# A change to a kernel

A Trainium2 kernel in raw Bass. Each change is traced through the code before it is run; then its result is given, and at the end why.

## The inputs

From the reference program:

~~~python
D_MODEL = 1024
BATCH = 1
SEQ = 1024
DEPTH = 1
GRID_W = 64
CTX_LEN = 256
D_MIX = D_MODEL
D_MLSTM = D_MIX // 2
D_CONV = D_MIX - D_MLSTM
M_HEADS = 4
V_DIM = D_MLSTM // M_HEADS
QK_DIM = V_DIM // 2
D_QK = M_HEADS * QK_DIM
N_GATES = 4 * M_HEADS
CHUNK = 128
CONV_WIDTH = 31
N_EXPERTS = 64
TOP_K = 8
D_EXPERT = D_MODEL // 4
D_SHARED = D_EXPERT
ROUTE_SCALE = 2.5
EXPERT_BLOCK = 128
EPS = 1e-6
IN_SPLITS = (D_QK, 2 * D_QK, 2 * D_QK + D_MLSTM, 2 * D_QK + 2 * D_MLSTM,
             2 * D_QK + 2 * D_MLSTM + N_GATES, 2 * D_QK + 2 * D_MLSTM + N_GATES + D_CONV)
D_IN = 2 * D_QK + 2 * D_MLSTM + N_GATES + 2 * D_CONV
CHUNK_2 = 64
LEFT_CHUNKS = 8
BAND = LEFT_CHUNKS + 1
ATTN_HEADS = 8
HEAD_DIM = 64
D_ATTN = ATTN_HEADS * HEAD_DIM
MAX_REL = 256
REL_FUTURE = CHUNK_2 - 1
N_REL = REL_FUTURE + MAX_REL + 1
D_SSM = D_MODEL // 2
SSM_GROUP = 16
SSM_GROUPS = D_SSM // SSM_GROUP
SSM_STATE = 64
STEP_MIN = 0.001
STEP_MAX = 0.1
N_BRANCH = 2
N_GROUPS = 4
TOP_K_2 = 2
def setup_inputs(seed=0):
    out = dict(first_inputs(seed))
    for name, value in second_inputs(seed + 1).items():
        if name != "x":
            out[name + "_2"] = value
    return out
def setup_inputs(seed=0):
    import zlib
    import numpy as np
    out = dict(_drawn_inputs(seed))
    spreads = {}
    factors = {'conv_ln_b': 2.819,
     'mix_norm_gain_2': 3.657,
     'b_gate_2': 8.0,
     'q_gain_2': 8.0,
     'k_gain_2': 5.985,
     'rel_bias_2': 5.44,
     'ssm_lambda_re_2': 64.0,
     'ssm_log_step_2': 18.887,
     'ssm_b_re_2': 31.728,
     'ssm_b_im_2': 24.624,
     'ssm_c_re_2': 28.848,
     'ssm_c_im_2': 24.952,
     'b_glu_2': 23.275,
     'group_bias_2': 46.705,
     'expert_bias_2': 33.413,
     'ssm_lambda_im_2': 6.289,
     'ffn_norm_gain_2': 4.721}
    for name, (base, spread) in spreads.items():
        noise = np.random.default_rng([zlib.crc32(name.encode()), seed]).standard_normal(out[name].shape)
        drawn = base * np.exp(spread * noise) if base else spread * noise
        out[name] = jnp.asarray(drawn.astype(out[name].dtype))
    for name, factor in factors.items():
        out[name] = (out[name] * factor).astype(out[name].dtype)
    return out
~~~

## The kernel

This version passes the check below. Parts that the changes do not touch are left out, as marked.

~~~python
import math
from contextlib import ExitStack
import concourse.bass as bass
from concourse import mybir
F32 = mybir.dt.float32
F32R = mybir.dt.float32r
I32 = mybir.dt.int32
ACT = mybir.ActivationFunctionType
ALU = mybir.AluOpType
AX_X = mybir.AxisListType.X
P = 128
D = 1024
# ... lines 13 to 24 left out
D_CONV = 512
C_GB = C_GA + D_CONV
KC = D_CONV // P
# ... lines 28 to 32 left out
NCOL = STEPS * 2 * H1
# ... lines 34 to 48 left out
def setup(nc, A, out):
# ... lines 50 to 52 left out
    s.psum = nc.alloc_psum_tensor("psum", [P, 8 * 512], F32)
    s.bank = [s.psum[:, i * 512:(i + 1) * 512] for i in range(8)]
# ... lines 55 to 60 left out
    s.convw = sb("convw", [P, TAPS * KC])
# ... lines 62 to 182 left out
def stage_condition(s):
    nc, A = s.nc, s.A
    with nc.sbuf_tensor("v1", [P, P], F32) as v1, nc.sbuf_tensor("v2", [18, P], F32) as v2, \
            nc.sbuf_tensor("v3", [TAPS * KC, P], F32) as v3, \
# ... lines 187 to 197 left out
        with nc.Block() as block:
# ... lines 199 to 223 left out
            def _(pe):
# ... lines 225 to 228 left out
                pe.transpose(s.bank[0][:, 256:256 + TAPS * KC], v3[:, :],
                             s.ident[0:TAPS * KC, 0:TAPS * KC]).then_inc(vecs_turned, 1)
# ... lines 231 to 277 left out
            def _(dve):
# ... lines 279 to 281 left out
                c.then(dve.tensor_copy(s.convw[:, :], s.bank[0][:, 256:256 + TAPS * KC]))
# ... lines 283 to 392 left out
def stage_project(s):
# ... lines 394 to 398 left out
    for kind, _, _ in plan:
# ... lines 400 to 404 left out
    with nc.sbuf_tensor("b_gt", [P, 2, N_GT], F32) as b_gt:
# ... lines 406 to 413 left out
        with nc.Block() as block, nc.sbuf_tensor("w_gt", [P, KD, N_GT], F32) as w_gt, \
# ... lines 415 to 471 left out
            def _(dve):
# ... lines 473 to 476 left out
                def taps(count):
                    nonlocal taps_done
                    for _ in range(min(count, TAPS * (n_sig // 2) - taps_done)):
                        m, tap = divmod(taps_done, TAPS)
                        w = s.convw[:, tap * KC + m:tap * KC + m + 1]
# ... lines 482 to 683 left out
    s.first_norm = FirstNorm(s)
def mixer_inputs(s):
    nc = s.nc
    sb = lambda name, shape: s.mixer.enter_context(nc.sbuf_tensor(name, shape, F32))
    s.first_norm.stage(s.mixer_weights.load_first)
    s.gates = sb("gates", [P, STEPS, N_GT])
    s.qkT = sb("qkT", [P, 4, T + CTX])
    s.k_tok = sb("k_tok", [P, STEPS, D_QK])
    s.v_aug = sb("v_aug", [P, STEPS, H1, DV + 1])
    s.sig_o = s.x[:, NT // 2:NT, :].rearrange("p t (a n) -> p (t a) n", a=2)
    s.upad, s.y = sb("upad", [P, ROWS, GRID + 2 * PAD]), sb("conv_y", [P, KC, T])
    s.E, s.EM, s.MX, s.EI, s.EN, s.WS, s.EA = (sb(n, [P, STEPS, 2, H1]) for n in ("E", "EM", "MX", "EI", "EN", "WS", "EA"))
    s.M = sb("M", [P, STEPS + 1, 2, H1])
    s.NMT = sb("NMT", [NCOL, P])
    s.hs = sb("hs", [P, NT * H1])
    s.second_sum = nc.dram_tensor("moe1_second", (T, D), F32, kind="Internal").ap()
    stage_project(s)
def stage_mlstm(s):
    nc = s.nc
    pairs = [(j, d, k) for j in range(STEPS) for d in range(2) for k in range(H1 // 2)]
    P0 = NC * H1
    PS = (STEPS - 1) * H1
    NV = len(pairs) - P0
    W = DV + 1
    s.h = s.x[:, 0:NT // 2, :].rearrange("p t (a n) -> p (t a) n", a=2)
    tile_of = lambda j, d: bwd_tile(j) if d else fwd_tile(j)
    finished = lambda j: [t for t in range(NT) if max(t + NC, STEPS - 1 - t) == j]
    N, INVERT, SCALE = 512, 0, 2 * KC + 4
    sqy = s.hT[:, 0:KC, :]
    s.rstd_y = s.hcT.rearrange("p k c -> p (k c)")[:, 1024:1024 + T]
    halves = [(n, m) for n in range(2) for m in range(KC)]
    piece = lambda i: s.rstd_y[:, i * P:(i + 1) * P]
    lanes = lambda i: slice(i * DK, (i + 1) * DK)
    with ExitStack() as stack:
        sb = lambda n, shape: stack.enter_context(nc.sbuf_tensor(n, shape, F32))
        neg_mask, decay, pt = sb("neg_mask", [P, 2, P]), sb("decay", [P, 2, H1, P]), sb("pt", [P, 2, 2, P])
        wv, state, inter, hsum = (sb(n, [P, 2, 2, W]) for n in ("wv", "c_state", "inter", "hsum"))
        dn, EA2 = sb("dn", [P, 2, 2, 2]), sb("EA2", [P, STEPS, 2, H1 // 2])
        of_head, of_group, group_of = sb("of_head", [NCOL, H1]), sb("of_group", [NCOL, 2 * STEPS]), sb("group_of", [NCOL, 2 * STEPS])
        NM_high, NM_low = (sb(f"NM_{n}", [NCOL, P]) for n in ("high", "low"))
        NM4 = [sb(f"NM4_{n}", [NCOL, H1, P]) for n in ("high", "low")]
        R = lambda ap: ap.bitcast(F32R)
        masks_set, maxima_set, maxima_done, masked, exp_ready = (sem(s, f"m_{x}") for x in ("masks_set", "maxima_set", "maxima_done", "masked", "exp_ready"))
        scores_done, pt_ready, wv_ready, local_done, state_moved = (sem(s, f"m_{x}") for x in ("scores_done", "pt_ready", "wv_ready", "local_done", "state_moved"))
        num_done, inter_ready, combined = (sem(s, f"m_{x}") for x in ("num_done", "inter_ready", "combined"))
        mean_done, centred, squared, var_done, var_read = (sem(s, f"y_{x}") for x in ("mean_done", "centred", "squared", "var_done", "var_read"))
        y_inv, y_root, y_done, out_done = (sem(s, f"y_{x}") for x in ("inv", "root", "done", "out_done"))
        sq = sb("m_sq", [P, P])
        zeros, zeros_set, zeros_stored = sb("zeros", [P, 512]), sem(s, "m_zeros_set"), sem(s, "m_zeros_stored")
        both = lambda first: s.psum[:, first * 512:(first + 2) * 512].rearrange("p (i n) -> p i n", i=2)
        out_banks = lambda v: 2 + 2 * (v % 2)
        with nc.Block() as block:
            @block.sync
            def _(sp):
                sp.wait_ge(zeros_set, 1)
                for i in range(2 * NT):
                    t, a = divmod(i, 2)
                    sp.dma_start(s.second_sum[t * P:(t + 1) * P, a * 512:(a + 1) * 512], zeros[:, :]).then_inc(zeros_stored, 16)
                sp.wait_ge(zeros_stored, 16 * 2 * NT)
            @block.gpsimd
            def _(pool):
                c = s.pool_c
                pool.memset(zeros[:, :], 0.0).then_inc(zeros_set, 1)
                for p, (j, d, k) in enumerate(pairs[:PS]):
                    if p == 2:
                        c.link(pool, pool.memset(neg_mask[:, :, :], 0.0))
                        pool.affine_select(out=neg_mask[:, 0, :], in_=neg_mask[:, 0, :], compare_op=ALU.is_ge, fill=NEG,
                                           base=0, pattern=[[1, P]], channel_multiplier=-1).then_inc(masks_set, 1)
                        pool.affine_select(out=neg_mask[:, 1, :], in_=neg_mask[:, 1, :], compare_op=ALU.is_ge, fill=NEG,
                                           base=0, pattern=[[-1, P]], channel_multiplier=1).then_inc(masks_set, 1)
                    if p >= 2:
                        pool.wait_ge(local_done, p - 1)
                    for i in range(2):
                        h = 2 * k + i
                        pool.tensor_scalar(wv[:, p % 2, i, :], s.v_aug[:, tile_of(j, d), h, :], s.WS[:, j, d, h:h + 1],
                                           None, ALU.mult).then_inc(wv_ready, 1)
            @block.tensor
            def _(pe):
                def maxima(g):
                    for i in range(2):
# ... lines 764 to 769 stand in the diff
                    for i in range(2):
                        last = pe.matmul(s.bank[i][:, 0:P], s.qkT[lanes(i), 2 + k, t0:t0 + P], s.qkT[lanes(i), k, t0:t0 + P],
                                         start=True, stop=True)
                    last.then_inc(scores_done, 1)
                for n, m in halves:
                    last = pe.matmul(s.bank[2 + n][:, :], s.ones[:, :], s.y[:, m, n * N:(n + 1) * N], start=(m == 0), stop=(m == KC - 1))
                    if m == KC - 1:
                        last.then_inc(mean_done, 1)
                for p, (j, d, k) in enumerate(pairs):
                    v = p - P0
                    if v in (-4, -3):
                        n = v + 4
                        for m in range(KC):
                            pe.wait_ge(squared, n * KC + m + 1)
                            last = pe.matmul(s.bank[4 + n][:, :], s.ones[:, :], sqy[:, m, n * N:(n + 1) * N], start=(m == 0), stop=(m == KC - 1))
                        last.then_inc(var_done, 1)
                    if v == 0:
                        pe.wait_ge(centred, 2 * KC)
                    if v == 1:
                        pe.wait_ge(var_read, 2)
                    if v == -1:
                        pe.wait_ge(maxima_set, 1)
                        maxima(0)
                        scores(0)
                    if v >= 0:
                        t0, bank = tile_of(j, d) * P, out_banks(v)
                        if v >= 2:
                            pe.wait_ge(combined, v - 1)
                        pe.wait_ge(state_moved, p - H1 + 1)
# ... lines 799 to 804 stand in the diff
                        for i in range(2):
                            last = pe.matmul(s.bank[bank + i][:, 0:W], pt[:, v % 2, i, :], s.v_aug[:, tile_of(j, d), 2 * k + i, :],
                                             start=True, stop=True)
                        last.then_inc(num_done, 1)
                        if v % 2 == 0 and v + 2 < NV:
                            pe.wait_ge(masked, v // 2 + 1)
                            maxima(v // 2 + 1)
                    if p < PS:
                        pe.wait_ge(wv_ready, 2 * (p + 1))
                        if p >= 1:
                            pe.wait_ge(state_moved, p)
                        for i in range(2):
                            h = 2 * k + i
                            last = pe.matmul(s.bank[7][lanes(i), 0:W], s.k_tok[:, tile_of(j, d), h * DK:(h + 1) * DK],
                                             wv[:, p % 2, i, :], start=True, stop=True)
                        last.then_inc(local_done, 1)
            @block.scalar
            def _(act):
                def exps(g):
                    j, d, _ = pairs[P0 + 2 * g]
                    act.wait_ge(masked, g + 1)
                    for h in range(H1):
                        one = decay[:, g % 2, h, :]
                        act.activation(one, one, ACT.Exp, bias=s.E[:, j, d, h:h + 1]).then_inc(exp_ready, 1)
                def square(t, h):
                    s.act_c.then(act.activation(sq[:, :], s.h[:, t, h * DV:(h + 1) * DV], ACT.Square, accum_out=s.hs[:, t * H1 + h:t * H1 + h + 1]))
                for i, (n, m) in enumerate(halves):
                    act.wait_ge(centred, i + 1)
                    act.activation(sqy[:, m, n * N:(n + 1) * N], s.y[:, m, n * N:(n + 1) * N], ACT.Square).then_inc(squared, 1)
                exps(0)
                for v in range(NV):
                    j, d, k = pairs[P0 + v]
                    if v % 2 == 1 and v + 1 < NV:
                        exps(v // 2 + 1)
                    act.wait_ge(num_done, v + 1)
                    if v >= 2:
                        act.wait_ge(combined, v - 1)
                    for i in range(2):
                        h = 2 * k + i
                        act.activation(inter[:, v % 2, i, :], s.bank[out_banks(v) + i][:, 256:256 + W], ACT.Copy,
                                       scale=s.EI[:, j, d, h:h + 1]).then_inc(inter_ready, 1)
                    ended = [(t, h) for t in finished(j - 1) for h in range(H1)]
                    r = v % H1
                    for t, h in ended[2 * r:2 * r + 2]:
                        act.wait_ge(state_moved, H1 * j)
                        s.act_c.wait(act)
                        square(t, h)
                    if v == SCALE - 2:
                        act.wait_ge(y_inv, 2 * KC)
                        act.activation(s.rstd_y, s.rstd_y, ACT.Sqrt).then_inc(y_root, 1)
                act.wait_ge(out_done, 1)
                for t in finished(STEPS - 1):
                    for h in range(H1):
                        s.act_c.wait(act)
                        square(t, h)
                s.act_c.wait(act)
            @block.vector
            def _(dve):
                c = s.dve_c
                heads = lambda i: s.EA[lanes(i), :, :, :].rearrange("p j d (k i) -> p (j d k) i", i=2)[:, :, i]
                unit = s.ident[0:NCOL, 0:NCOL]
                c.then(dve.memset(state[:, :, :, :], 0.0))
                for i in range(2):
                    c.then(dve.tensor_copy(EA2[lanes(i), :, :, :].rearrange("p j d k -> p (j d k)"), heads(i)))
                c.then(dve.tensor_reduce(of_group[:, :], unit.rearrange("p (g h) -> p g h", h=H1), AX_X, ALU.add))
                c.link(dve, dve.tensor_reduce(of_head[:, :], unit.rearrange("p (g h) -> p h g", h=H1), AX_X, ALU.add))
                c.then(dve.tensor_copy(R(group_of[:, :]), of_group[:, :]))
                c.link(dve, dve.tensor_copy(R(NM_high[:, :]), s.NMT[:, :]))
                c.link(dve, dve.tensor_tensor(R(NM_low[:, :]), s.NMT[:, :], NM_high[:, :], ALU.subtract))
                for h in range(H1):
                    for to, of in zip(NM4, (NM_high, NM_low)):
                        c.then(dve.tensor_scalar(R(to[:, h, :]), of[:, :], of_head[:, h:h + 1], None, ALU.mult))
                c.wait(dve)
                dve.sem_inc(maxima_set, 1)
                for n, m in halves:
                    if m == 0:
                        dve.wait_ge(mean_done, n + 1)
                    y = s.y[:, m, n * N:(n + 1) * N]
                    dve.scalar_tensor_tensor(y, s.bank[2 + n][:, :], -1.0 / D_CONV, y, ALU.mult, ALU.add).then_inc(centred, 1)
                def mask(g):
# ... lines 885 to 898 left out
                for p, (j, d, k) in enumerate(pairs):
# ... lines 900 to 904 left out
                    if v >= 0:
                        dve.wait_ge(inter_ready, 2 * (v + 1))
                        H, D2 = hsum[:, v % 2, :, :], dn[:, v % 2, :, :]
                        dve.tensor_tensor(H, both(out_banks(v))[:, :, 0:W], inter[:, v % 2, :, :], ALU.add).then_inc(combined, 1)
# ... lines 909 to 932 left out
                    if INVERT <= v < INVERT + 2 * KC:
                        dve.wait_ge(var_read, 2)
                        dve.reciprocal(piece(v - INVERT), piece(v - INVERT)).then_inc(y_inv, 1)
                    if SCALE <= v < SCALE + 2 * KC:
# ... lines 937 to 942 left out
                dve.wait_ge(y_done, 2 * KC)
def stage_mix(s):
# ... lines 945 to 950 left out
    with nc.Block() as block:
# ... lines 952 to 983 left out
        def _(act):
            act.wait_ge(h_inv, 1)
            act.activation(s.hs[:, :], s.hs[:, :], ACT.Sqrt).then_inc(h_root, 1)
            for u in range(NU):
                for i in (2 * u, 2 * u + 1):
                    n, m = divmod(i, KC)
# ... lines 990 to 1034 left out
    R = staticmethod(lambda ap: ap.bitcast(F32R))
# ... lines 1036 to 1073 left out
        R = self.R
# ... lines 1075 to 1155 left out
        s, R = self.s, self.R
# ... lines 1157 to 1573 left out
    R, CHUNKS = TC * K, ND // TC
# ... lines 1575 to 1577 left out
        key, blocks, before = sb("key", [P, NT, E]), sb("blocks", [P, E]), sb("before", [P, NT + 1, E])
# ... lines 1579 to 1786 left out
    R = lambda ap: ap.bitcast(F32R)
# ... lines 1788 to 2086 left out
        to, bank = self.place(i)
# ... lines 2088 to 2093 left out
        to, bank = self.place(i)
# ... lines 2095 to 2386 left out
    R = staticmethod(lambda ap: ap.bitcast(F32R))
# ... lines 2388 to 2439 left out
        s, R = self.s, self.R
# ... lines 2441 to 2508 left out
        s, R, sums = self.s, self.R, self.sums
# ... lines 2510 to 2576 left out
        s, R, sums, ssm = self.s, self.R, self.sums, self.ssm
# ... lines 2578 to 2749 left out
        s, (n, _) = self.s, self.keys(u // 2)
# ... lines 2751 to 2802 left out
        n, _ = self.keys(u // 2)
# ... lines 2804 to 2811 left out
        n, _ = self.keys(u // 2)
# ... lines 2813 to 2845 left out
        n, _ = self.keys(u // 2)
# ... lines 2847 to 2857 left out
        n, _ = self.keys(u // 2)
# ... lines 2859 to 2919 left out
    WT, TM, MG, R, SP, U, UT = (t[n] for n in ("WT", "TM", "MG", "R", "SP", "U", "UT"))
# ... lines 2921 to 3237 left out
        t["R"] = sb("ssm_R", [P, 2, 2, GG // 2, NCH])
# ... lines 3239 to 3261 left out
    R = lambda ap: ap.bitcast(F32R)
# ... lines 3263 to 3426 left out
        return self.s.bank[7 if t in range(*self.BATCHES[7]) else 6][:, t * self.NL:(t + 1) * self.NL]
# ... lines 3428 to 3568 left out
~~~

## The check

Each version is built for the chip and then run in the instruction-level simulator with its race detector on. The run must end, and the outputs must be finite and agree with the reference within bounds. A version can fail by a data race, a semaphore race, a deadlock, NaN or inf, wrong values, a read of memory that it has not written, or a refusal by the build. The simulator fills memory that was never written with NaN and refuses most reads of bytes that still belong to an earlier tile.

## Change 1, to the kernel above

~~~diff
--- before.py
+++ after.py
@@ -764,6 +764,9 @@
                         last = pe.matmul(s.bank[6].rearrange("p (h n) -> p h n", h=H1), R(group_of[:, NC * 2 + g:NC * 2 + g + 1]).to_broadcast([NCOL, P]),
                                          R(NM4[i][:, :, :]), start=(i == 0), stop=(i == 1))
                     last.then_inc(maxima_done, 1)
+                def keep_running(v):
+                    for _ in range(8 if v < 2 * KC else 4):
+                        pe.matmul(s.bank[out_banks(v)][:, 0:256].rearrange("p (h n) -> p h n", h=2), R(NM_high[:, :]), R(NM4[0][:, 0:2, :]), start=True, stop=True)
                 def scores(v):
                     j, d, k = pairs[P0 + v]
                     t0 = tile_of(j, d) * P
@@ -799,6 +802,7 @@
                         for i in range(2):
                             pe.matmul(s.bank[bank + i][:, 256:256 + W], s.qkT[lanes(i), k, t0:t0 + P], state[lanes(i), d, k, :],
                                       start=True, stop=True)
+                        keep_running(v)
                         pe.wait_ge(pt_ready, v + 1)
                         if v + 1 < NV:
                             scores(v + 1)
~~~

### Trace

1. Hunk 1 (at 764) defines `keep_running(v)` on PE. It issues 8 matmuls when `v < 2 * KC`, otherwise 4. The output is columns 0:256 of `s.bank[out_banks(v)]`, the stationary operand is `R(NM_high)`, the moving operand is `R(NM4[0][:, 0:2, :])`, and each has start and stop set. Hunk 2 (at 799) calls it for each v >= 0, between the two inter matmuls (columns 256:256+W) and `pe.wait_ge(pt_ready, v + 1)`. No semaphore, buffer or wait is added or removed.

2. Shapes. SEQ 1024 and CTX 256 give 8 + 2 = 10 steps of 128, so NCOL = 10*2*4 = 80. Stationary [80, 128] and moving [80, 2, 128] contract over 80 rows and give 128 partitions by 2*128 = 256 columns. The output view `"p (h n) -> p h n", h=2` is [128, 2, 128], 1 KiB inside one 2 KiB bank. Both operands are in SBUF and start at partition 0. `maxima` already multiplies F32R operands over the same 80 rows, with 512 moving columns. Names `R`, `KC`, `out_banks`, `NM_high` and `NM4` are all in scope.

3. Are the F32R operands produced as F32R? `dve.tensor_copy(R(NM_high[:, :]), s.NMT[:, :])` writes NM_high through R, and `dve.tensor_scalar(R(to[:, h, :]), ...)` writes every head of NM4 through R. The slice 0:2 holds heads 0 and 1, both filled by the h loop. Legal, and fully written.

4. Is the write ordered before PE's first read? DVE does `c.wait(dve)` and then `dve.sem_inc(maxima_set, 1)`. PE does `pe.wait_ge(maxima_set, 1)` at v == -1, before its first `keep_running(0)` at v = 0. NM_high is also read by the NM_low and NM4 instructions ahead of that wait. No later printed line writes NM_high or NM4. This closes.

5. PSUM reuse at v = 0: out_banks(0) = 2. The mean sums in banks 2 and 3 are read by the DVE centring, 2*KC = 8 increments of `centred`. PE executes `pe.wait_ge(centred, 2 * KC)` at v == 0 before the output matmuls. At v = 1 the bank is 4, which held the variance; `pe.wait_ge(var_read, 2)` precedes, with the reads themselves in left-out lines. The inter matmuls already write these same banks under these same waits, and a collision goes by bank, so widening the columns names no new bank.

6. Middle trip, v = 6: bank 2, last used by v = 4. `pe.wait_ge(combined, 5)` means DVE has finished combine 4, which itself waited for `inter_ready` 10, so ACT's read of v = 4 is over too. Readers of v = 5 use banks 4 and 5. Last trip, v = NV-1: the same gate, `combined >= NV-2`. For v's own bank, ACT waits `num_done` v+1 and DVE waits `inter_ready` 2(v+1), both behind the later num matmul. The Trainium skill's TensorE page states that matmuls start and complete in program order, so num_done covers the added ones. No collision.

7. Does the filler destroy inter? Its columns are 0:256, while inter is 256:385 (W = 129). Start clears written bits for the whole bank but, by the skill's PSUM page, not data; inter is a closed group with no further accumulation, and the num matmul's start already cleared those bits. Data at 256:385 survives for ACT.

8. Does the filler leak into num? The num matmul to 0:W has `start=True`, so it overwrites columns 0:129. Columns 129:256 keep filler; DVE takes `[:, :, 0:W]` and ACT takes 256:256+W, so no printed line reads them. Bank+1 is not touched by the filler. Values are products of NM values, which `maxima` already uses; their magnitudes come from left-out lines, but columns 0:129 are replaced.

9. Row tiles: the PSUM page warns of two row tiles writing one bank. The inter matmul i = 0 uses rows 0-63 into `bank`; i = 1 uses rows 64-127 into bank+1. The filler spans rows 0-79 and writes `bank`, whose previous writer used rows 0-63, which the filler also occupies, so it is no disjoint tile running beside it. The filler and the 128-row num matmul both start at row 0. The next `scores` writes banks 0 and 1. No disjoint row tiles share a bank.

10. Deadlock and lifetime: PE gains only finite work before `pt_ready`. The scores behind pt for v were issued one trip earlier, so pt does not depend on the filler. At the end, the final num matmul follows the last filler and feeds `num_done`, so NM_high is idle before the buffers go. No wait counts PE matmuls in general.

11. Weighing: no fault found. The riskiest access is the filler write to `bank[out_banks(v)]` with start set beside live inter data; it closes by the disjoint columns and by the overwriting num matmul with `start=True`, and against older readers by `pe.wait_ge(combined, v - 1)`. The filler evidently keeps the PE clock warm. Expected to pass; remaining doubt lies in left-out lines.

Verdict before the run: it passes the check (chance of passing: 93 in 100).

### Result

The version passed the check. It also gave the right result on a Trainium2 chip.

## Why change 1 passed

A near version failed with a data race:

~~~text
PsumBankConflict: PSUM bank conflict (core 0): DVE READ(psum) and the earlier PE WRITE(psum) both use PSUM bank 7, partitions 0-31, and nothing orders them: the earlier instruction is PE instruction #648 and engine DVE is only synchronized with PE instructions through #638.
Prior Instruction I-2295 :  PE Matmult out=[dt.float32@psum_set+3840:[[4096, 128], [1, 256]]] in=[dt.float32r@NM4_high_set:[[512, 80], [1, 256]], dt.float32r@NM_high_set:[[128, 80], [1, 128]]] start_tensor_calc=True stop_tensor_calc=True tile_size=(128, 128) tile_position=(0, 0) 
[cut]
~~~

From that version to this one:

~~~diff
--- before.py
+++ after.py
@@ -767,5 +767,5 @@
                 def keep_running(v):
                     for _ in range(8 if v < 2 * KC else 4):
-                        pe.matmul(s.bank[7][:, 256:512].rearrange("p (h n) -> p h n", h=2), R(NM_high[:, :]), R(NM4[0][:, 0:2, :]), start=True, stop=True)
+                        pe.matmul(s.bank[out_banks(v)][:, 0:256].rearrange("p (h n) -> p h n", h=2), R(NM_high[:, :]), R(NM4[0][:, 0:2, :]), start=True, stop=True)
                 def scores(v):
                     j, d, k = pairs[P0 + v]
~~~

The easiest break is a PSUM bank conflict: `keep_running` adds PE writes whose own instructions signal nothing, and a conflict goes by bank, not column. This version writes `s.bank[out_banks(v)]`, alternating banks 2 and 4.

From v = 2 on, older readers are held off by `pe.wait_ge(combined, v - 1)`; at v = 0 and v = 1 the waits on `centred` and `var_read` stand in its place. For v = 6 it means DVE has finished combine 4, which came after ACT's two reads for v = 4. Current readers come later still: ACT waits `num_done` v + 1, signalled by a num matmul issued after the fillers. The Trainium skill says matmuls complete in program order, so that signal covers them.

The near version wrote `s.bank[7][:, 256:512]`. Bank 7 also holds the local products `s.bank[7][lanes(i), 0:W]`, signalled by `local_done` before the next trip's fillers. The message shows a DVE read of bank 7 unordered with filler #648, DVE being synchronized only through #638. The DVE read is likely the state move, whose lines are left out. `pe.wait_ge(state_moved, p - H1 + 1)` does not cover the latest pair; `pe.wait_ge(state_moved, p)` comes only after the fillers.

Data also survives: inter occupies 256:385, a start clears bits and not data, and the num matmul overwrites 0:129. The deciding bank rule is the PSUM page's and the message's; the ordering is the code's.

The trace in hindsight. The forecast was right. Step 6 decided it, with its own `num_done` argument covering the fillers for the current bank's readers. The recount agrees: 80 rows and 256 columns match the message's operand shapes, bank 2 serves v = 6, `combined` 5 covers v = 4, and `inter_ready` is 10 there. Step 5 rested on left-out `var_read` readers and step 8 on left-out magnitudes; the clock-warming purpose in step 11 is a guess. The simulator pass settles those two doubts for its run, and the correct chip result was reported separately.

To carry over. When filler matmuls are added to a PSUM bank, check that every reader of the whole bank, not just of the columns written, is finished before them or is ordered after their completion, as here by a wait on a later matmul's semaphore, directly or through another engine.
